# A change to a kernel

A Trainium2 kernel in raw Bass. Each change is traced through the code before it is run; then its result is given, and at the end why.

## The inputs

From the reference program:

~~~python
D_MODEL = 2048
BATCH = 1
SEQ = 256
DEPTH = 2
D_MIX = D_MODEL
EPS = 1e-6
SWA_HEAD_DIM = 64
SWA_HEADS = D_MIX // 2 // SWA_HEAD_DIM
SWA_KV_HEADS = 4
SWA_GROUP = SWA_HEADS // SWA_KV_HEADS
SWA_WIDTH = SWA_HEADS * SWA_HEAD_DIM
SWA_KV_WIDTH = SWA_KV_HEADS * SWA_HEAD_DIM
WINDOW = 128
ROT_DIM = SWA_HEAD_DIM // 4
ROPE_THETA = 500000.0
SG_WIDTH = D_MIX // 4
SG_GROUPS = 8
SG_GROUP_DIM = SG_WIDTH // SG_GROUPS
SG_CHUNK = 128
GLA_HEADS = 4
GLA_WIDTH = D_MIX // 4
GLA_DV = GLA_WIDTH // GLA_HEADS
GLA_DK = GLA_DV // 2
GLA_KEY_WIDTH = GLA_HEADS * GLA_DK
GLA_GATE_RANK = 16
GLA_GATE_TAU = 16.0
GLA_CHUNK = 64
IN_SIZES = (SWA_WIDTH, SWA_KV_WIDTH, SWA_KV_WIDTH,
            SG_WIDTH, SG_WIDTH,
            GLA_KEY_WIDTH, GLA_KEY_WIDTH, GLA_WIDTH,
            GLA_GATE_RANK,
            D_MIX)
IN_PROJ_WIDTH = SWA_WIDTH + 2 * SWA_KV_WIDTH + 2 * SG_WIDTH + 2 * GLA_KEY_WIDTH + GLA_WIDTH + GLA_GATE_RANK + D_MIX
HEAD_DIM = 128
N_HEADS_A = 12
def setup_inputs(seed=0):
    out = dict(first_inputs(seed))
    for name, value in second_inputs(seed + 1).items():
        if name != "x":
            out[name + "_2"] = value
    return out
def setup_inputs(seed=0):
    import zlib
    import numpy as np
    out = dict(_drawn_inputs(seed))
    spreads = {}
    factors = {'b_mod': 3.039,
     'g_post': 2.669,
     'swa_sinks': 8.0,
     'sg_b': 2.745,
     'sg_ln_g': 7.812,
     'sg_ln_b': 32.957,
     'gla_b_gate': 3.918,
     'gla_norm_g': 3.744,
     'b_forget_2': 64.0,
     'b_gate_2': 59.376,
     'w_up_a_2': 5.097,
     'w_up_b_2': 2.948}
    for name, (base, spread) in spreads.items():
        noise = np.random.default_rng([zlib.crc32(name.encode()), seed]).standard_normal(out[name].shape)
        drawn = base * np.exp(spread * noise) if base else spread * noise
        out[name] = __import__('jax').numpy.asarray(drawn.astype(out[name].dtype))
    for name, factor in factors.items():
        out[name] = (out[name] * factor).astype(out[name].dtype)
    return out
~~~

## The kernel

This version passes the check below. Parts that the changes do not touch are left out, as marked.

~~~python
from contextlib import ExitStack
import numpy as np
import concourse.bass as bass
from concourse import mybir
F32 = mybir.dt.float32
F32R = mybir.dt.float32r
U32 = mybir.dt.uint32
I32 = mybir.dt.int32
ACT = mybir.ActivationFunctionType
ALU = mybir.AluOpType
AX = mybir.AxisListType
P = 128
SEQ = 256
TB = SEQ // P
D = 2048
KT = D // P
CW = 512
NCW = D // CW
GK = 2
SLOTS = 4
LINE = 128
NEG = -1.0e30
DEPTH = 2
# ... lines 24 to 26 left out
HPG = CW // HD
NGRP = 2 * NH2 // HPG
KT_UP = W2 // P
ALPHA = float((2 * DEPTH) ** 0.25)
# ... lines 31 to 43 left out
    for kind, _ in chunks:
# ... lines 45 to 91 left out
    raw, whi, wlo = rings
# ... lines 93 to 95 left out
    def sb(name, shape, dt=F32):
        return ctx.enter_context(nc.sbuf_tensor(name, shape, dt))
    def sem(name):
        return ctx.enter_context(nc.semaphore(name))
# ... lines 100 to 106 left out
    qT = sb("qT", [P, HPG, SEQ])
    kT = sb("kT", [P, HPG, SEQ])
# ... lines 109 to 134 left out
    eps = sb("eps", [P, 1])
    s_hi = sem("c_hi")
    s_lo = sem("c_lo")
    s_used = sem("c_used")
    s_acc = [sem(f"c_acc{i}") for i in range(2)]
    s_tfull = sem("c_tfull")
    s_thi = sem("c_thi")
    s_tfree = [sem(f"c_tfree{i}") for i in range(2)]
# ... lines 143 to 163 left out
    s_xn = sem("c_xn")
    s_xnp = sem("c_xnp")
    s_half = sem("c_half")
# ... lines 167 to 180 left out
    def multiplied(l, c):
        return s_used, at(l, GRAN2, SLOTS + FIRST2[c] + granules2(c))
    def acc_read(l, c):
        return s_acc[c % 2], at(l, nch // 2, c // 2 + 2)
# ... lines 185 to 188 left out
    def copied(l, name):
        return s_tfree[FILL2[name] % 2], at(l, NF2 // 2, FILL2[name] // 2 + 2)
    def filled(l, name):
        return s_tfull, at(l, NF2, FILL2[name] + 1)
    def bank_t(name):
        return psT[FILL2[name] % 2]
# ... lines 195 to 208 left out
        for i, (tb, start, width) in enumerate(PIECES):
# ... lines 210 to 237 left out
            def hi(n, l=l):
                act.wait_ge(s_w[n % SLOTS], at(l, 16 * GRAN2 // SLOTS, 16 * (n // SLOTS + 1)))
                act.wait_ge(s_used, at(l, GRAN2, n + 1))
                act.activation(whi[:, n % SLOTS, :], raw[:, n % SLOTS, :], ACT.Copy).then_inc(s_hi, 1)
# ... lines 242 to 334 left out
            def link(ins):
                links[0] += 1
                ins.then_inc(s_self, 1)
                dve.wait_ge(s_self, links[0])
            def lo(n, l=l):
                dve.wait_ge(s_hi, at(l, GRAN2, n + 1))
                dve.tensor_tensor(wlo[:, n % SLOTS, :], raw[:, n % SLOTS, :], whi[:, n % SLOTS, :].bitcast(F32),
                                  ALU.subtract).then_inc(s_lo, 1)
# ... lines 343 to 371 left out
            def gained(start, width, l):
                cols = slice(start, start + width)
                dve.wait_ge(s_xs, at(l, TB, TB))
                link(dve.tensor_tensor(x[:, :, cols], x[:, :, cols],
                                       gb[:, 0, cols].unsqueeze(1).broadcast_to([P, TB, width]), ALU.mult))
                return dve.tensor_tensor(x[:, :, cols], x[:, :, cols],
                                         gb[:, 1, cols].unsqueeze(1).broadcast_to([P, TB, width]), ALU.add)
# ... lines 379 to 567 left out
            def fill(name):
                i = FILL2[name]
                pe.wait_ge(s_tfree[i % 2], at(l, NF2 // 2, i // 2 + 1))
                kind, bank = name[0], bank_t(name)
                if kind in "xyaqk":
                    if kind == "x":
                        if name[1] < 2 * NV2:
                            pe.wait_ge(s_xn, at(l, 2 * NV2, name[1] + 1))
                        else:
                            pe.wait_ge(s_xnp, at(l, 2 * (NCW - NV2), name[1] - 2 * NV2 + 1))
                        src, col = x, 2 * P * name[1]
                    elif kind == "y":
                        pe.wait_ge(s_y, at(l, NCW, name[1] // 2 + 1))
                        src, col = y, 2 * P * name[1]
                    elif kind == "a":
                        pe.wait_ge(s_att, at(l, TB * NGRP, TB * (name[1] + 1)))
                        src, col = z, 2 * P * name[2]
                    else:
                        if name[1] < 3:
                            pe.wait_ge(s_rope, at(l, NGRP, 2 * name[1] + 1 + (kind == "k")))
                        else:
                            pe.wait_ge(*acc_read(l, group_chunk(name[1]) + (kind == "k")))
                        src, col = stage, 2 * P * name[2]
                    if name in (("x", 0), ("x", 1)):
                        for k in range(4):
                            t = pe.transpose(bank[:, k * P:(k + 1) * P], x[:, name[1], k * P:(k + 1) * P], ident[:])
                    else:
                        for k in range(2):
                            for tb in range(TB):
                                t = pe.transpose(bank[:, k * SEQ + tb * P:k * SEQ + (tb + 1) * P],
                                                 src[:, tb, col + k * P:col + (k + 1) * P], ident[:])
                else:
                    pe.wait_ge(s_exp, at(l, 3 * NGRP, 3 * name[1] + name[2] + 1))
                    for k in range(4):
                        t = pe.transpose(bank[:, k * P:(k + 1) * P], prob[:, name[2], k * P:(k + 1) * P], ident[:])
                t.then_inc(s_tfull, 1)
# ... lines 604 to 636 left out
            def accumulate(c, g, order):
                ahead, alow = (ahi, alo) if CHUNKS2[c][0] == "u" else (xhi, xlo)
                products = ((ahead, whi), (alow, whi), (ahead, wlo))
                n = FIRST2[c] + g
                for q, k, tb in order:
                    a, b = products[q]
                    kk = GK * g + k
                    m = pe.matmul(acc[c % 2][:, tb, :], a[:, kk, tb * P:(tb + 1) * P],
                                  b[:, n % SLOTS, k * CW:(k + 1) * CW], start=(kk == 0 and q == 0),
                                  stop=(kk == GK * granules2(c) - 1 and q == 2))
                return m
# ... lines 648 to 651 left out
            def one_row(c, g, tb):
                n = FIRST2[c] + g
                if tb == 0:
                    high(n)
                accumulate(c, g, [(q, k, tb) for q in (0, 1) for k in range(GK)])
                if tb == 0:
                    low(n)
                return accumulate(c, g, [(2, k, tb) for k in range(GK)])
            def leading():
                fill(("x", 0))
                if l == 0:
                    fill(("x", 1))
                pe.wait_ge(*copied(l, ("x", 0)))
                pe.wait_ge(s_acc[0], at(l, nch // 2, 1))
                for g in range(LEAD):
                    one_row(0, g, 0)
                    if g == 0 and l:
                        fill(("x", 1))
                pe.wait_ge(*copied(l, ("x", 1)))
                for g in range(LEAD):
                    one_row(0, g, 1).then_inc(s_used, 1)
                    if g == 0:
                        fill(("x", 2))
            def closing():
                c = nch - 1
                last = range(granules2(c) - CLOSING[l], granules2(c))
                for tb in range(TB):
                    for g in last:
                        m = one_row(c, g, tb)
                        if tb == 1:
                            m.then_inc(s_used, 1)
                        elif g == last[-1]:
                            m.then_inc(s_half, 1)
# ... lines 685 to 732 left out
        for kind, j in CHUNKS2:
# ... lines 734 to 742 left out
A_HEADS = 16
A_HD = 64
A_W = A_HEADS * A_HD
A_KV = 4
A_KVW = A_KV * A_HD
# ... lines 748 to 750 left out
S_W = D // 4
# ... lines 752 to 755 left out
G_DK = 64
G_KW = G_HEADS * G_DK
# ... lines 758 to 764 left out
CHUNKS1 = [("gqk", A_W + 2 * A_KVW + 2 * S_W), ("gv", A_W + 2 * A_KVW + 2 * S_W + 2 * G_KW), ("kv", A_W),
# ... lines 766 to 769 left out
GPC = KT // GK
NCH1 = len(CHUNKS1) + NCW
GRAN1 = NCH1 * GPC
R_OUT = len(CHUNKS1) * GPC
# ... lines 774 to 778 left out
AHEAD = SLOTS - 1
TOGETHER = (4, 3)
def place(l, r):
    n = TOGETHER[l]
    return (r % n, r // n) if r < n * GPC else divmod(r, GPC)
def done(l, c):
    return max(r for r in range(GRAN1) if place(l, r)[0] == c) + 1
EARLY = 2 * KT
LATE = [(0, 2, kt, half) for kt in range(KT) for half in range(2)]
LATE += [(1, third, kt, half) for kt in range(KT) for third in range(2) for half in range(2)]
LATE += [(1, 2, kt, half) for kt in range(KT) for half in range(2)]
# ... lines 790 to 795 stand in the diff
    steps += [(1, 21 + 2 * i) for i in range(32)]
    return {step: i for i, step in enumerate(steps)}
LATE_AT = late_steps()
assert sorted(LATE_AT.values()) == list(range(len(LATE)))
SCALED = [max(i for i, m in enumerate(LATE) if m[:2] == (1, 1) and m[2] == 2 * j + 1) for j in range(GPC)]
GATED = [max(i for i, m in enumerate(LATE) if m[:2] == (l, 2)) for l in range(DEPTH)]
# ... lines 802 to 819 left out
def ring_uses(item):
    if item in ITEM:
        return ITEM[item] // RING + 1 + (R_RING // SLOTS if ITEM[item] % RING < SLOTS else 0)
    return item[1] // SLOTS + 1
def h_fill(l, r):
    c, g = place(l, r)
# ... lines 826 to 836 stand in the diff
        out += [("ak", l, 0), ("ak", l, 1)]
    if r in (39, 46):
        out += [("aq", l, (r - 39) // 7, 0), ("aq", l, (r - 39) // 7, 1)]
    for grp, b in enumerate(R_SWA):
# ... lines 841 to 874 left out
FILL1 = {name: i for i, name in enumerate(n for s in STEPS1 for n in fills1(*s))}
UNIT1 = {name: i for i, name in enumerate(n for s in STEPS1 for n in units1(*s))}
def first_block(nc, ctx, x, rings, ps, dram, ident, s_next=None):
    raw, whi, wlo = rings
# ... lines 879 to 881 left out
    def sb(name, shape, dt=F32):
        return ctx.enter_context(nc.sbuf_tensor(name, shape, dt))
    def sem(name):
        return ctx.enter_context(nc.semaphore(name))
    hhi = sb("hhi", [P, KT, SEQ], F32R)
    hlo = sb("hlo", [P, KT, SEQ], F32R)
# ... lines 888 to 890 left out
    gain = sb("gain", [P, D])
    stage = sb("b_stage", [P, TB, CW])
    zt = sb("zt", [P, TB, CW])
    scr = sb("scr", [P, 6, CW])
    rt = sb("rt", [P, CW])
    av = sb("av", [P, TB, A_KVW])
    kT = sb("b_kT", [P, A_KV, SEQ])
    qT = sb("b_qT", [P, A_HEADS // 2, SEQ])
# ... lines 899 to 905 left out
    one = sb("b_one", [P, 1])
# ... lines 907 to 922 left out
    shift = sb("shift", [P, DEPTH, KT])
    scale = sb("scale", [P, DEPTH, KT])
# ... lines 925 to 933 left out
    sq = sb("sq", [P, TB, NCW])
    rms = sb("rms", [P, 2, TB])
    gsq = sb("gsq", [P, 2, TB, G_HEADS])
    stats = sb("b_stats", [P, TB, 6])
    mv = sb("b_mv", [P, TB, 2])
# ... lines 939 to 944 stand in the diff
    s_used = sem("b_used")
    s_acc = [sem(f"b_acc{i}") for i in range(2)]
    s_tfull = sem("b_tfull")
    s_thi = sem("b_thi")
    s_tfree = [sem(f"b_tfree{i}") for i in range(2)]
# ... lines 950 to 963 left out
    s_mcol = sem("b_mcol")
# ... lines 965 to 972 left out
    s_sq = sem("b_sq")
    s_half = sem("b_half")
    s_osq = sem("b_osq")
    s_ssum = sem("b_ssum")
    s_rms = sem("b_rms")
    s_xn = sem("b_xn")
    s_h = sem("b_h")
# ... lines 980 to 991 left out
    s_var = sem("b_var")
    s_std = sem("b_std")
# ... lines 994 to 999 stand in the diff
    lnr = sgl[:, 1, :].rearrange("p (a n) -> p a n", a=2)
    gv = gain[:, 0:TB * CW].rearrange("p (b n) -> p b n", b=TB)
    gqT, gkT = gain[:, TB * CW:(TB + 1) * CW], gain[:, (TB + 1) * CW:(TB + 2) * CW]
    kk = scr[:, 4:6, :]
    qq = [y[:, :, (2 + i) * CW:(3 + i) * CW] for i in range(2)]
    xT = [qT[:].rearrange("p h t -> p (h t)"), gain[:]]
    big = [mraw[:].rearrange("p a n -> p (a n)"), scr[:, 0:4, :].rearrange("p a n -> p (a n)"),
           sgl[:].rearrange("p a n -> p (a n)"), y[:, 0, :], y[:, 1, :]]
# ... lines 1008 to 1016 stand in the diff
    def chunk(l, name):
        return l * NCH1 + (len(CHUNKS1) + name if isinstance(name, int) else C1[name])
    def multiplied(c):
        l, k = divmod(c, NCH1)
        return s_used, GRAN1 * l + done(l, k)
    def split(n):
        return s_lo, n + 1
# ... lines 1024 to 1028 left out
    def bank_a(c):
        return quad[c % NCH1] if outside(c) else acc[turn(c) % 2]
    def acc_sem(c):
        return s_four[c % NCH1 - 2] if outside(c) else s_acc[turn(c) % 2]
    def acc_read(c):
        return acc_sem(c), c // NCH1 + 1 if outside(c) else turn(c) // 2 + 1
    def acc_free(c):
        return acc_sem(c), c // NCH1 if outside(c) else turn(c) // 2
# ... lines 1037 to 1042 left out
    def filled(name):
        return s_tfull, FILL1[name] + 1
    def copied(name):
        return s_tfree[FILL1[name] % 2], FILL1[name] // 2 + 1
    def bank_t(name):
        return psT[FILL1[name] % 2]
    def split_index(name):
        return GPC * (2 * name[1] + (name[0] == "y")) + name[2]
# ... lines 1051 to 1059 left out
        kind, i = item
# ... lines 1061 to 1082 left out
        for tb in range(TB):
# ... lines 1084 to 1143 left out
    def _(act):
        def hi(n):
            act.wait_ge(*landed(("w", n)))
            if n >= SLOTS:
                act.wait_ge(s_used, n - SLOTS + 1)
            act.activation(whi[:, n % SLOTS, :], slot(("w", n)), ACT.Copy).then_inc(s_hi, 1)
        def fill_copy(name, dst, rows=P, n=CW):
            act.wait_ge(*filled(name))
            act.activation(dst, bank_t(name)[0:rows, 0:n], ACT.Copy).then_inc(s_tfree[FILL1[name] % 2], 1)
        def fill_hi(name):
            if name[0] == "h":
                _, l, i = name
                if l == 0:
                    act.wait_ge(s_mcol, i + 1)
                else:
                    act.wait_ge(*filled(name))
                    act.wait_ge(s_mcol, GPC + i + 1)
                if i >= 2:
                    act.wait_ge(s_h, GPC * l + i - 1)
                src = zt[:, i % 2, :]
                for k in range(2):
                    kt, cols = 2 * i + k, slice(k * SEQ, (k + 1) * SEQ)
                    last = act.activation(src[:, cols], (bank_t(name) if l else xT_of(i))[:, cols], ACT.Identity,
                                          scale=scale[:, l, kt:kt + 1], bias=shift[:, l, kt:kt + 1])
                if l:
                    last.then_inc(s_tfree[FILL1[name] % 2], 1)
                else:
                    last.then_inc(s_aff, 1)
                act.wait_ge(*(copied(name) if l else (s_aff, i + 1)))
            else:
                act.wait_ge(*filled(name))
                act.wait_ge(s_used, GRAN1 * name[1] + R_OUT - GPC + y_tile(name[2]) // GK + 1)
# ... lines 1176 to 1223 stand in the diff
                    act.wait_ge(s_ang, 1)
                    act.activation(cs[:].rearrange("p a b n -> p (a b n)"),
                                   ang[:, 0:2].rearrange("p a b n -> p (a b n)"), ACT.Sin).then_inc(s_trig, 1)
                if R_OUT <= r < R_OUT + GPC:
                    fill_hi(("y", l, r - R_OUT))
                if r == R_CG - 5 + 4 * (1 - l):
                    act.wait_ge(s_par, 16 * n_par * (l + 1))
                    act.activation(wghi[:], wg[:], ACT.Copy).then_inc(s_wg, 1)
                if r == done(l, C1["gqk"]) + 3:
                    c = chunk(l, "gqk")
                    act.wait_ge(*multiplied(c))
                    act.activation(stage[:, :, 0:G_KW], bank_a(c)[:, :, 0:G_KW], ACT.Copy, scale=G_DK ** -0.5)
                    act.activation(stage[:, :, G_KW:], bank_a(c)[:, :, G_KW:], ACT.Copy).then_inc(acc_sem(c), 1)
# ... lines 1237 to 1290 left out
                for grp, b in enumerate(R_SWA):
                    if 5 <= r - b <= 7:
# ... lines 1293 to 1297 left out
                        for i in range(n):
                            p = act.activation(scr[:, u, i * w:(i + 1) * w], scr[:, u, i * w:(i + 1) * w], ACT.Exp,
                                               bias=mx[:, u, i:i + 1], accum_out=den[:, min(u, 1), h0 + i:h0 + i + 1])
# ... lines 1301 to 1317 left out
                if r in (R_GO + 3, R_GO + 4):
                    tb = r - R_GO - 3
                    act.wait_ge(*filled(("go", l, tb)))
                    act.activation(y[:, tb, 3 * CW:], bank_t(("go", l, tb))[:], ACT.Copy)\
                        .then_inc(s_tfree[FILL1["go", l, tb] % 2], 1)
# ... lines 1323 to 1326 left out
                if r in R_Z:
                    i = R_Z.index(r)
                    c = chunk(l, f"z{Z_ORDER[i]}")
                    act.wait_ge(*multiplied(c))
                    if i == 0:
                        act.wait_ge(*filled(("sg", l, 1)))
                    else:
# ... lines 1334 to 1348 stand in the diff
        def link(ins):
            links[0] += 1
            ins.then_inc(s_self, 1)
            dve.wait_ge(s_self, links[0])
        def lo(n):
            dve.wait_ge(s_hi, n + 1)
            dve.tensor_tensor(wlo[:, n % SLOTS, :], slot(("w", n)), whi[:, n % SLOTS, :].bitcast(F32),
                              ALU.subtract).then_inc(s_lo, 1)
        def fill_lo(name):
            dve.wait_ge(s_thi, split_index(name) + 1)
            if name[0] == "h":
                k, src = 2 * name[2], zt[:, name[2] % 2, :]
                signal = s_h
            else:
                k, src = y_tile(name[2]), bank_t(name)[:]
# ... lines 1364 to 1366 left out
        def tile(n):
            dve.wait_ge(s_m[n % len(big)], 16 * (n // len(big) + 1))
            kt, third = n // 2, 1 - n % 2
            dve.scalar_tensor_tensor(out=big[n % len(big)], in0=big[n % len(big)], scalar=1.0, in1=crow[:], op0=ALU.mult,
                                     op1=ALU.mult, accum_out=mcol[:, third, kt, 0:1]).then_inc(s_macc, 1)
        def late(i):
            _, third, kt, part = LATE[i]
            dve.wait_ge(*landed(("m", i)))
            dve.scalar_tensor_tensor(out=slot(("m", i)), in0=slot(("m", i)), scalar=1.0,
                                     in1=crow[:, part * MOD_W:(part + 1) * MOD_W], op0=ALU.mult, op1=ALU.mult,
                                     accum_out=mcol[:, third, kt, part:part + 1]).then_inc(s_macc, 1)
        def summed(third, kts):
            link(dve.tensor_tensor(mcol[:, third, kts, 0], mcol[:, third, kts, 0], mcol[:, third, kts, 1], ALU.add))
        def columns_of(l, j):
# ... lines 1381 to 1390 left out
            link(dve.scalar_tensor_tensor(out=scale[:, l, kts], in0=mcol[:, 1, kts, 0], scalar=1.0,
                                          in1=mbias[:, l, 1, kts], op0=ALU.add, op1=ALU.add))
            dve.tensor_tensor(scale[:, l, kts], scale[:, l, kts], gpre[:, l, kts], ALU.mult).then_inc(s_mcol, 1)
        def gate_columns(l):
            if l:
                dve.wait_ge(*copied(("gt", l - 1)))
            dve.wait_ge(s_macc, EARLY + GATED[l] + 1)
# ... lines 1398 to 1425 stand in the diff
            t1, t2 = v4[:, :, :, 0:half], v4[:, :, :, half:ROT]
            n = TB * heads * half
# ... lines 1428 to 1469 left out
        def angles():
# ... lines 1471 to 1489 left out
            dve.tensor_scalar(a, t, -1.0, float(np.pi / 2), ALU.mult, ALU.add).then_inc(s_ang, 1)
        dve.memset(ones[:], 1.0).then_inc(s_mem, 1)
        dve.memset(eps[:], EPS).then_inc(s_mem, 1)
# ... lines 1493 to 1510 stand in the diff
                        tile(n)
                    columns_of(0, r // 4)
# ... lines 1513 to 1519 stand in the diff
                if l == 0 and h_fill(l, r) is not None:
# ... lines 1521 to 1528 stand in the diff
                if r == R_CG + 6:
                    name = ("gl", l)
                    flat = la[:].rearrange("p b n -> p (b n)")
                    dve.wait_ge(*unit_full(name))
                    dve.tensor_tensor(la[:], bank_s(name)[:].rearrange("p (b n) -> p b n", b=TB),
                                      gbias[:].unsqueeze(1).broadcast_to([P, TB, G_KW]), ALU.add)\
# ... lines 1535 to 1537 left out
                    dve.tensor_tensor(zt[:, 0, :], zt[:, 0, :], flat, ALU.min).then_inc(s_neg, 1)
# ... lines 1539 to 1546 left out
                for i in range(-1, len(LEVELS)):
# ... lines 1548 to 1555 left out
                    if r == (R_LEVEL + 6 + 3 * i if i >= 0 else R_LEVEL + 1):
                        for odd in range(2):
# ... lines 1558 to 1560 left out
                            if i == 0:
                                dst = stx[:].rearrange("p (k o) t -> p k o t", o=2)[:, :, odd, :]
# ... lines 1563 to 1623 left out
                if r in (68, 69):
                    tb = r - 68
                    name = ("sg", l, tb)
                    dve.wait_ge(*filled(name))
                    dve.tensor_tensor(rt[:].rearrange("p (g e) -> p g e", e=S_GD),
                                      bank_t(name)[:].rearrange("p (g e) -> p g e", e=S_GD),
                                      sgb[:].unsqueeze(2).broadcast_to([P, S_G, S_GD]), ALU.add)\
                        .then_inc(s_tfree[FILL1[name] % 2], 1)
                    dve.wait_ge(*copied(name))
                    link(dve.tensor_tensor(y[:, tb, 2 * CW:3 * CW], y[:, tb, 2 * CW:3 * CW], rt[:], ALU.mult))
                if r - 1 in R_Z:
                    j = Z_ORDER[R_Z.index(r - 1)]
                    dve.wait_ge(*acc_read(chunk(l, f"z{j}")))
# ... lines 1637 to 1643 stand in the diff
                    if i in GATED:
# ... lines 1645 to 1661 stand in the diff
        pe.wait_ge(s_c, 16)
        for j in range(NCW):
            t = pe.matmul(quad[j // TB][:, j % TB, :], ones[0:1, :], crow[0:1, j * CW:(j + 1) * CW], start=True, stop=True)
        t.then_inc(s_crow, 1)
        pe.wait_ge(s_ident, 16)
        def fill(name):
            i, bank, kind, l = FILL1[name], bank_t(name), name[0], name[1]
            need(pe, (s_tfree[i % 2], i // 2))
            if kind == "x":
                for tb in range(TB):
                    pe.wait_ge(s_x[tb], 16)
                pe.wait_ge(s_xn, NCW)
                for k in range(2):
                    for tb in range(TB):
# ... lines 1676 to 1681 stand in the diff
                pe.wait_ge(s_xn, NCW * l + name[2] // 2 + 1)
                src, cols = y, [P * (2 * name[2] + k) for k in range(2)]
            elif kind == "y":
                pe.wait_ge(s_ym, NCW * l + name[2] // 2 + 1)
                src, cols = y, [P * (y_tile(name[2]) + k) for k in range(2)]
            elif kind in ("gq", "gk"):
                pe.wait_ge(*acc_read(chunk(l, "gqk")))
                src, cols = stage, [(kind == "gk") * G_KW + k * P for k in range(2)]
            elif kind == "ak":
                pe.wait_ge(s_rope, 3 * l + 1)
                src, cols = kk, [P * (2 * name[2] + k) for k in range(2)]
            elif kind == "gt":
                pe.wait_ge(s_gcol, l + 1)
                pe.transpose(bank[0:KT, 0:P], gcol[:], ident[:]).then_inc(s_tfull, 1)
                return
            elif kind == "aq":
                pe.wait_ge(s_rope, 3 * l + 2 + name[2])
                src, cols = qq[name[2]], [P * (2 * name[3] + k) for k in range(2)]
# ... lines 1700 to 1749 left out
        def unit(name):
# ... lines 1751 to 1763 left out
            elif kind == "sc":
# ... lines 1765 to 1780 left out
                for k, (kcol, qcol) in enumerate(spans):
                    for half, out in enumerate((bank, pair_bank)):
                        rows = slice(half * G_DK, (half + 1) * G_DK)
# ... lines 1784 to 1787 left out
            elif kind == "s":
                _, _, grp, tb, odd = name
# ... lines 1790 to 1792 left out
                if tb == 0:
                    if grp == 0:
                        for k in range(2):
                            pe.wait_ge(*copied(("ak", l, k)))
                    for k in range(2):
                        pe.wait_ge(*copied(("aq", l, grp // 2, k)))
                w = (tb + 1) * P
                for i in range(2):
                    for half, out in enumerate((bank, bank_s(("s", l, grp, tb, 1)))):
                        rows = slice(half * A_HD, (half + 1) * A_HD)
                        m = pe.matmul(out[:, i * w:(i + 1) * w], qT[rows, 2 * grp + i, tb * P:(tb + 1) * P],
                                      kT[rows, grp, 0:w], start=True, stop=True)
# ... lines 1805 to 1811 stand in the diff
            if (l, r) == (0, R_CG):
                for i in (2, 3):
                    pe.wait_ge(*acc_read(i))
            for name in fills1(l, r):
                fill(name)
            for name in units1(l, r):
                unit(name)
# ... lines 1819 to 1852 stand in the diff
    half = ROT // 2
    inv = np.float32(500000.0) ** (-(np.arange(half, dtype=np.float32) * np.float32(2.0 / ROT)))
    s, t = np.arange(P)[:, None], np.arange(P)[None, :]
# ... lines 1856 to 1860 left out
        after = (t // (2 * m)) * 2 * m + m
# ... lines 1862 to 1916 left out
def program(nc, dram):
    with ExitStack() as ctx:
        def sb(name, shape, dt=F32):
            return ctx.enter_context(nc.sbuf_tensor(name, shape, dt))
        sb("border", [P, LINE // 4 * 3])
        x = sb("x", [P, TB, D])
        ident = sb("ident", [P, P])
        rings = (sb("raw", [P, SLOTS, GK * CW]), sb("whi", [P, SLOTS, GK * CW], F32R),
                 sb("wlo", [P, SLOTS, GK * CW], F32R))
        acc = [ctx.enter_context(nc.psum_tensor(f"acc{i}", [P, TB, CW], F32)) for i in range(2)]
        psT = ctx.enter_context(nc.psum_tensor("psT", [P, TB, CW], F32))
        psS = ctx.enter_context(nc.psum_tensor("psS", [P, TB, CW], F32))
# ... lines 1929 to 1933 left out
def kernel(x, c, positions, w_mod, b_mod, g_pre, g_post, w_in, w_out, swa_sinks, sg_w, sg_b, sg_ln_g, sg_ln_b,
# ... lines 1935 to 1944 left out
    dram = {name: nc.dram_tensor(f"in_{name}", a.shape, mybir.dt.from_np(a.dtype), kind="ExternalInput").ap()
            for name, a in arrays.items()}
    dram["out"] = nc.dram_tensor("out_x", (SEQ, D), F32, kind="ExternalOutput").ap()
    dram["gate"] = nc.dram_tensor("gate_rows", (D,), F32).ap()
    dram["cum"] = nc.dram_tensor("cum_rows", (NH2, SEQ), F32).ap()
# ... lines 1950 to 1952 left out
~~~

## The check

Each version is built for the chip and then run in the instruction-level simulator with its race detector on. The run must end, and the outputs must be finite and agree with the reference within bounds. A version can fail by a data race, a semaphore race, a deadlock, NaN or inf, wrong values, a read of memory that it has not written, or a refusal by the build. The simulator fills memory that was never written with NaN and refuses most reads of bytes that still belong to an earlier tile. The race detector takes semaphore waits and drains, with what follows from them, as order. Queue order serves between TensorE's matmuls and transposes, except in the row-tile case below; on another engine it does not order a compute instruction's write after an earlier compute instruction's read, whatever the distance. It also counts as data races, when nothing orders them, two engines on one PSUM bank and 32-partition quadrant, reads included; two matmuls from different row tiles of one tiling mode into one bank and quadrant; and two Pool instructions in which different Q7 cores both read or both write the same 16 partitions, the cores being counted from each operand's start partition. A wait on an engine's compute instruction covers its earlier compute instructions. Most reads of SBUF or PSUM bytes last written under another tensor's name are refused, padding included.

## Change 1, to the kernel above

~~~diff
--- before.py
+++ after.py
@@ -790,6 +790,9 @@
 R_RING = TOGETHER[0] * GPC
 R_FULL = (62, 63, 64, 70, 71, 77, 99, 119)
 RING = SLOTS + 2
+CLOSE1 = 2
+LEAD1 = AHEAD
+QUARTER = GK * P
 def late_steps():
     steps = [(0, r) for r in range(R_RING, GRAN1) if r not in R_FULL]
     steps += [(1, 1 + i) for i in range(16)]
@@ -826,11 +829,11 @@
     return g if c == 0 else None
 def h_steps(l, r):
     n = TOGETHER[l]
-    return [r // n + 2] if l and r % n == 0 and r // n + 2 < GPC else []
+    return [r // n + 1] if l and r and r % n == 0 and r // n + 1 < GPC else []
 def fills1(l, r):
     if r < 0:
         return [("x", 0, i) for i in range(GPC)]
-    out = [("h", l, i) for i in ([0, 1] if l and r == 0 else []) + h_steps(l, r)]
+    out = [("hr", l, 0), ("hr", l, 1), ("h", l, 1)] if l and r == 0 else [("h", l, i) for i in h_steps(l, r)]
     if r == 34:
         out += [("gq", l), ("gk", l)]
     if r == 37:
@@ -939,6 +942,10 @@
     diag = sb("diag", [P, TB, P])
     lstd = sb("lstd", [P, 2, TB])
     eps = sb("b_eps", [P, 1])
+    cross = sb("cross", [P, TB, 2, NCW])
+    crosses = sb("crosses", [P, TB, 2])
+    ssq = sb("ssq", [P, TB])
+    rms_in = sb("rms_in", [P, 2, TB])
     s_w = [sem(f"b_w{i}") for i in range(RING)]
     s_hi = sem("b_hi")
     s_lo = sem("b_lo")
@@ -994,6 +1001,11 @@
     s_vn = sem("b_vn")
     s_ym = sem("b_ym")
     s_xd = sem("b_xd")
+    s_yq = sem("b_yq")
+    s_qsq = sem("b_qsq")
+    s_xa = sem("b_xa")
+    s_rhi = sem("b_rhi")
+    s_rlo = sem("b_rlo")
     s_self = sem("b_self")
     block = ctx.enter_context(nc.Block())
     sgw = sgl[:, 0, :].rearrange("p (g n) -> p g n", n=P)
@@ -1008,9 +1020,9 @@
     quad = [acc[0], acc[1], ps_s, ps_t]
     def xT_of(i):
         return xT[i // 4][:, (i % 4) * CW:(i % 4 + 1) * CW]
-    def junk(l):
-        tile = scr[:].rearrange("p a n -> p (a n)") if l else y[:, 0, :]
-        return tile.bitcast(mybir.dt.bfloat16)
+    junk = scr[:].rearrange("p a n -> p (a n)").bitcast(mybir.dt.bfloat16)
+    junk_q = qT[:].rearrange("p h t -> p (h t)").bitcast(mybir.dt.bfloat16)
+    junk_c = kT[:].rearrange("p h t -> p (h t)")
     def need(eng, sv):
         if sv[1] > 0:
             eng.wait_ge(*sv)
@@ -1176,48 +1188,67 @@
                 src = bank_t(name)[:]
             k = 2 * name[2] if name[0] == "h" else y_tile(name[2])
             act.activation(hhi[:, k:k + 2, :], src.rearrange("p (k t) -> p k t", k=2), ACT.Copy).then_inc(s_thi, 1)
-        def root(n):
-            act.wait_ge(s_ssum, n + 1)
-            act.activation(rms[:, 0, :], rms[:, 1, :], ACT.Sqrt, scale=1.0 / D, bias=eps[:, 0:1]).then_inc(s_rms, 1)
-        def x_squares(l):
-            for j in range(NCW):
-                if l:
-                    act.wait_ge(s_xd, NCW * (l - 1) + j + 1)
-                for tb in range(TB):
-                    last = act.activation(junk(l)[:, (TB * j + tb) * CW:(TB * j + tb + 1) * CW],
-                                          x[:, tb, j * CW:(j + 1) * CW], ACT.Square, accum_out=sq[:, tb, j:j + 1])
-                last.then_inc(s_sq, 1)
-        def out_chunk(l, j):
-            c = chunk(l, j)
+        def root(n, dst, src):
+            act.wait_ge(s_ssum, n)
+            act.activation(dst, src, ACT.Sqrt, scale=1.0 / D, bias=eps[:, 0:1]).then_inc(s_rms, 1)
+        def fill_hi_row(tb):
+            name, cols = ("hr", 1, tb), slice(tb * P, (tb + 1) * P)
+            act.wait_ge(*filled(name))
+            act.wait_ge(s_mcol, GPC + 1)
+            src = zt[:, 0, :].rearrange("p (k t) -> p k t", k=2)[:, :, cols]
+            bank = bank_t(name).rearrange("p (k t) -> p k t", k=2)[:, :, cols]
+            for k in range(GK):
+                last = act.activation(src[:, k, :], bank[:, k, :], ACT.Identity, scale=scale[:, 1, k:k + 1],
+                                      bias=shift[:, 1, k:k + 1])
+            last.then_inc(s_tfree[FILL1[name] % 2], 1)
+            act.wait_ge(*copied(name))
+            act.activation(hhi[:, 0:GK, cols], src, ACT.Copy).then_inc(s_thi if tb else s_rhi, 1)
+        def normalise(j, start, stop):
+            act.wait_ge(s_xd, j + 1)
             for tb in range(TB):
-                if tb == 0 and j == NCW - 1:
-                    act.wait_ge(s_half, l + 1)
-                else:
-                    act.wait_ge(*multiplied(c))
-                k = TB * j + tb
-                act.activation(junk(1)[:, k * CW:(k + 1) * CW], bank_a(c)[:, tb, :], ACT.Square,
-                               accum_out=sq[:, tb, j:j + 1]).then_inc(s_osq, 1)
+                last = act.activation(y[:, tb, start:stop], x[:, tb, start:stop], ACT.Identity,
+                                      scale=rms_in[:, 1, tb:tb + 1])
+            last.then_inc(s_xn, 1)
+        def out_squares(l, j, tb):
+            k = TB * j + tb
+            act.activation(junk[:, k * CW:(k + 1) * CW], bank_a(chunk(l, j))[:, tb, :], ACT.Square,
+                           accum_out=sq[:, tb, j:j + 1]).then_inc(s_osq, 1)
+        def gained_squares(j, tb):
+            k = TB * j + tb
+            return act.activation(junk_q[:, k * CW:(k + 1) * CW], y[:, tb, j * CW:(j + 1) * CW], ACT.Square,
+                                  accum_out=cross[:, tb, 1, j:j + 1])
+        def turn_rows(l):
+            act.activation(one[:], eps[:, 0:1], ACT.Sqrt)
+            for tb in range(TB):
+                act.wait_ge(*(multiplied(chunk(l, NCW - 1)) if tb else (s_half, l + 1)))
+                out_squares(l, NCW - 1, tb)
+                if (l, tb) == (0, 1):
+                    fill_hi_row(0)
+                root(2 + 2 * TB * l + (2 - l) * tb, rms[:, 0, tb:tb + 1], rms[:, 1, tb:tb + 1])
+                if l == 0:
+                    act.wait_ge(s_yq, tb + 1)
+                    gained_squares(NCW - 1, tb).then_inc(s_qsq, 1)
+                    root(3 + 2 * tb, rms_in[:, 0, tb:tb + 1], ssq[:, tb:tb + 1])
         act.wait_ge(s_mem, 2)
         act.wait_ge(s_x[0], 16)
-        act.activation(qT[:].rearrange("p h t -> p (h t)").bitcast(mybir.dt.bfloat16)[:, 0:D], x[:, 0, :], ACT.Square, accum_out=rms[:, 1, 0:1]).then_inc(s_sq, NCW)
+        act.activation(qT[:].rearrange("p h t -> p (h t)").bitcast(mybir.dt.bfloat16)[:, 0:D], x[:, 0, :], ACT.Square, accum_out=ssq[:, 0:1]).then_inc(s_sq, 1)
         act.wait_ge(s_crow, 1)
         for j in range(NCW):
             bank = quad[j // TB][:, j % TB, :]
             t = act.activation(crow[:, j * CW:(j + 1) * CW], bank, ACT.Silu)
         t.then_inc(s_silu, 1)
-        act.wait_ge(s_sq, NCW)
-        root(0)
+        act.wait_ge(s_sq, 1)
+        root(1, rms[:, 0, :], ssq[:])
         for i in range(GPC):
             fill_copy(("x", 0, i), xT_of(i))
         for l in range(DEPTH):
-            if l:
-                x_squares(l)
-                root(2 * l)
             for r in range(GRAN1):
-                if l and h_fill(l, r) is not None:
+                if l and h_fill(l, r):
                     fill_hi(("h", l, h_fill(l, r)))
                 if l == 0 or r >= AHEAD:
                     hi(GRAN1 * l + r)
+                if l and r in (1, 4, 7):
+                    normalise(1 + r // 3, CW * (1 + r // 3), CW * (2 + r // 3))
                 if l == 0 and r in [1] + list(range(2 * TOGETHER[0] - 1, TOGETHER[0] * GPC, TOGETHER[0])):
                     fill_hi(("h", l, r // TOGETHER[0]))
                 if (l, r) == (0, 24):
@@ -1334,15 +1365,27 @@
                         act.wait_ge(s_ym, NCW * l + i)
                     act.activation(stage[:], bank_a(c)[:], ACT.Silu).then_inc(acc_sem(c), 1)
                 if r >= R_OUT + GPC and (r - R_OUT) % GPC == 3:
-                    out_chunk(l, (r - R_OUT) // GPC - 1)
+                    j = (r - R_OUT) // GPC - 1
+                    act.wait_ge(*multiplied(chunk(l, j)))
+                    for tb in range(TB):
+                        out_squares(l, j, tb)
+                if l == 0 and r >= R_OUT + GPC and (r - R_OUT) % GPC == 6:
+                    j = (r - R_OUT) // GPC - 1
+                    act.wait_ge(*acc_read(chunk(l, j)))
+                    for tb in range(TB):
+                        gained_squares(j, tb)
                 if r == R_GATE[l] + AHEAD:
                     need(act, (s_gbuf, 16 * l))
                     fill_copy(("gt", l), grow[:], KT, P)
-            for r in range(AHEAD if l + 1 < DEPTH else 0):
-                hi(GRAN1 * (l + 1) + r)
-            act.activation(one[:], eps[:, 0:1], ACT.Sqrt)
-            out_chunk(l, NCW - 1)
-            root(2 * l + 1)
+            if l + 1 < DEPTH:
+                for r in range(CLOSE1):
+                    hi(GRAN1 * (l + 1) + r)
+            turn_rows(l)
+            if l + 1 < DEPTH:
+                for r in range(CLOSE1, LEAD1):
+                    hi(GRAN1 * (l + 1) + r)
+                fill_hi_row(1)
+                normalise(0, QUARTER, CW)
     @block.vector
     def _(dve):
         links = [0]
@@ -1398,28 +1441,76 @@
             summed(2, slice(0, KT))
             link(dve.tensor_tensor(gcol[:], mcol[:, 2, :, 0], mbias[:, l, 2, :], ALU.add))
             dve.tensor_tensor(gcol[:], gcol[:], gpost[:, l, :], ALU.mult).then_inc(s_gcol, 1)
-        def inverse_root(n):
-            dve.wait_ge(s_rms, n + 1)
-            link(dve.reciprocal(rms[:, 1, :], rms[:, 0, :]))
-        def row_squares(l):
-            dve.wait_ge(s_sq, NCW * (l + 1))
-            dve.tensor_reduce(rms[:, 1, :], sq[:], AX.X, ALU.add).then_inc(s_ssum, 1)
-        def normalise(j):
+        def inverse_root(n, dst, src):
+            dve.wait_ge(s_rms, n)
+            link(dve.reciprocal(dst, src))
+        def gained(l, j, tb):
             cols = slice(j * CW, (j + 1) * CW)
-            for tb in range(TB):
-                last = dve.tensor_scalar(y[:, tb, cols], x[:, tb, cols], rms[:, 1, tb:tb + 1], None, ALU.mult)
-            last.then_inc(s_xn, 1)
-        def gained(l, j):
+            return dve.tensor_tensor(y[:, tb, cols], bank_a(chunk(l, j))[:, tb, :], gain[:, cols], ALU.mult)
+        def crossed(j, tb):
             cols = slice(j * CW, (j + 1) * CW)
+            return dve.scalar_tensor_tensor(out=junk_c[:, tb * CW:(tb + 1) * CW], in0=x[:, tb, cols], scalar=2.0,
+                                            in1=y[:, tb, cols], op0=ALU.mult, op1=ALU.mult,
+                                            accum_out=cross[:, tb, 0, j:j + 1])
+        def out_chunk(l, j):
             c = chunk(l, j)
             for tb in range(TB):
                 dve.wait_ge(s_osq, TB * (NCW * l + j) + tb + 1)
-                if (j, tb) == (NCW - 1, TB - 1):
-                    dve.tensor_reduce(rms[:, 1, :], sq[:], AX.X, ALU.add).then_inc(s_ssum, 1)
                 if (j, tb) == (0, 0):
                     dve.wait_ge(s_gain, 16 * (l + 1))
-                last = dve.tensor_tensor(y[:, tb, cols], bank_a(c)[:, tb, :], gain[:, cols], ALU.mult)
+                last = gained(l, j, tb)
             last.then_inc(acc_sem(c), 1)
+            if l == 0:
+                dve.wait_ge(*acc_read(c))
+                for tb in range(TB):
+                    last = crossed(j, tb)
+                link(last)
+        def added(tb, start, stop):
+            cols = slice(start, stop)
+            return dve.scalar_tensor_tensor(out=x[:, tb, cols], in0=y[:, tb, cols], scalar=rms[:, 1, tb:tb + 1],
+                                            in1=x[:, tb, cols], op0=ALU.mult, op1=ALU.add)
+        def fill_lo_row(tb):
+            cols = slice(tb * P, (tb + 1) * P)
+            dve.wait_ge(*((s_thi, split_index(("h", 1, 0)) + 1) if tb else (s_rhi, 1)))
+            dve.tensor_tensor(hlo[:, 0:GK, cols], zt[:, 0, :].rearrange("p (k t) -> p k t", k=2)[:, :, cols],
+                              hhi[:, 0:GK, cols].bitcast(F32), ALU.subtract).then_inc(s_h if tb else s_rlo, 1)
+        def turn_row(l, tb):
+            c = chunk(l, NCW - 1)
+            dve.wait_ge(s_osq, TB * (NCW * l + NCW - 1) + tb + 1)
+            dve.tensor_reduce(rms[:, 1, tb:tb + 1], sq[:, tb, :], AX.X, ALU.add).then_inc(s_ssum, 1)
+            gained(l, NCW - 1, tb).then_inc(s_yq, 1)
+            dve.wait_ge(s_yq, TB * l + tb + 1)
+            if l:
+                inverse_root(2 + 2 * TB + tb, rms[:, 1, tb:tb + 1], rms[:, 0, tb:tb + 1])
+                for j in range(NCW):
+                    last = added(tb, j * CW, (j + 1) * CW)
+                if tb == 0:
+                    link(last)
+                else:
+                    last.then_inc(acc_sem(c), 1)
+                return
+            ins = crossed(NCW - 1, tb)
+            if tb == 0:
+                link(ins)
+            else:
+                ins.then_inc(acc_sem(c), 1)
+                dve.wait_ge(*acc_read(c))
+                fill_lo_row(0)
+            dve.wait_ge(s_qsq, tb + 1)
+            link(dve.tensor_reduce(crosses[:, tb, :], cross[:, tb, :, :], AX.X, ALU.add))
+            inverse_root(2 + 2 * tb, rms[:, 1, tb:tb + 1], rms[:, 0, tb:tb + 1])
+            link(dve.scalar_tensor_tensor(out=crosses[:, tb, 0:1], in0=crosses[:, tb, 1:2], scalar=rms[:, 1, tb:tb + 1],
+                                          in1=crosses[:, tb, 0:1], op0=ALU.mult, op1=ALU.add))
+            dve.scalar_tensor_tensor(out=ssq[:, tb:tb + 1], in0=crosses[:, tb, 0:1], scalar=rms[:, 1, tb:tb + 1],
+                                     in1=ssq[:, tb:tb + 1], op0=ALU.mult, op1=ALU.add).then_inc(s_ssum, 1)
+            link(added(tb, 0, QUARTER))
+            inverse_root(3 + 2 * tb, rms_in[:, 1, tb:tb + 1], rms_in[:, 0, tb:tb + 1])
+            dve.tensor_scalar(y[:, tb, 0:QUARTER], x[:, tb, 0:QUARTER], rms_in[:, 1, tb:tb + 1], None, ALU.mult)\
+                .then_inc(s_xa, 1)
+        def rest_added(start, stop):
+            for tb in range(TB):
+                last = added(tb, start, stop)
+            last.then_inc(s_xd, 1)
         def rope(src, heads):
             half = ROT // 2
             v4 = src.rearrange("p b (h e) -> p b h e", e=A_HD)
@@ -1493,18 +1584,13 @@
         dve.wait_ge(s_mem, 2)
         dve.wait_ge(s_x[1], 16)
         dve.scalar_tensor_tensor(out=gain[:], in0=x[:, 1, :], scalar=1.0, in1=x[:, 1, :], op0=ALU.mult, op1=ALU.mult,
-                                 accum_out=rms[:, 1, 1:2]).then_inc(s_ssum, 1)
-        inverse_root(0)
+                                 accum_out=ssq[:, 1:2]).then_inc(s_ssum, 1)
+        inverse_root(1, rms[:, 1, :], rms[:, 0, :])
         dve.wait_ge(s_ident, 16)
         for tb in range(TB):
             dve.tensor_scalar(diag[:, tb, :], ident[:], rms[:, 1, tb:tb + 1], None, ALU.mult).then_inc(s_xn, NCW // TB)
         dve.wait_ge(s_silu, 1)
         for l in range(DEPTH):
-            if l:
-                row_squares(l)
-                inverse_root(2 * l)
-                for j in range(2):
-                    normalise(j)
             for r in range(GRAN1):
                 if l == 0 and h_fill(l, r) is not None:
                     for n in range(4 * (r // 4), 4 * (r // 4) + 4):
@@ -1513,7 +1599,7 @@
                 if (l, r) == (0, 10):
                     dve.wait_ge(s_const, 48)
                     angles()
-                if l and h_fill(l, r) is not None:
+                if l and h_fill(l, r):
                     fill_lo(("h", l, h_fill(l, r)))
                 if l == 0 or r >= AHEAD:
                     lo(GRAN1 * l + r)
@@ -1521,8 +1607,8 @@
                     fill_lo(("h", l, h_fill(l, r)))
                 if R_OUT <= r < R_OUT + GPC:
                     fill_lo(("y", l, r - R_OUT))
-                if l and r in (2, 4):
-                    normalise(1 + r // 2)
+                if l and r in (2, 5):
+                    rest_added(CW * (2 + r // 3), CW * (3 + r // 3))
                 if r == R_CG - 4 + 4 * (1 - l):
                     dve.wait_ge(s_wg, 2 * l + 1)
                     dve.tensor_tensor(wglo[:], wg[:], wghi[:].bitcast(F32), ALU.subtract).then_inc(s_wg, 1)
@@ -1637,7 +1723,7 @@
                     dve.tensor_tensor(y[:, :, j * CW:(j + 1) * CW], y[:, :, j * CW:(j + 1) * CW], stage[:], ALU.mult)\
                         .then_inc(s_ym, 1)
                 if r >= R_OUT + GPC and (r - R_OUT) % GPC == 3:
-                    gained(l, (r - R_OUT) // GPC - 1)
+                    out_chunk(l, (r - R_OUT) // GPC - 1)
                 if (l, r) in LATE_AT:
                     i = LATE_AT[l, r]
                     late(i)
@@ -1645,17 +1731,17 @@
                         gate_columns(GATED.index(i))
                     if i in SCALED:
                         columns_of(1, SCALED.index(i))
-            for r in range(AHEAD if l + 1 < DEPTH else 0):
-                lo(GRAN1 * (l + 1) + r)
-            gained(l, NCW - 1)
-            inverse_root(2 * l + 1)
-            dve.wait_ge(*acc_read(chunk(l, NCW - 1)))
-            for j in range(NCW):
-                cols = slice(j * CW, (j + 1) * CW)
-                for tb in range(TB):
-                    last = dve.scalar_tensor_tensor(out=x[:, tb, cols], in0=y[:, tb, cols], scalar=rms[:, 1, tb:tb + 1],
-                                                    in1=x[:, tb, cols], op0=ALU.mult, op1=ALU.add)
-                last.then_inc(s_xd, 1)
+            if l + 1 < DEPTH:
+                for r in range(CLOSE1):
+                    lo(GRAN1 * (l + 1) + r)
+            for tb in range(TB):
+                turn_row(l, tb)
+            if l + 1 < DEPTH:
+                for r in range(CLOSE1, LEAD1):
+                    lo(GRAN1 * (l + 1) + r)
+                fill_lo_row(1)
+                rest_added(QUARTER, CW)
+                rest_added(CW, 2 * CW)
     @block.tensor
     def _(pe):
         pe.wait_ge(s_mem, 2)
@@ -1676,6 +1762,14 @@
                         kt = 2 * name[2] + k
                         t = pe.matmul(bank[:, k * SEQ + tb * P:k * SEQ + (tb + 1) * P], x[:, tb, kt * P:(kt + 1) * P],
                                       diag[:, tb, :], start=True, stop=True)
+                t.then_inc(s_tfull, 1)
+                return
+            if kind == "hr":
+                tb = name[2]
+                pe.wait_ge(s_xa, tb + 1)
+                for k in range(GK):
+                    t = pe.transpose(bank[:, k * SEQ + tb * P:k * SEQ + (tb + 1) * P], y[:, tb, k * P:(k + 1) * P],
+                                     ident[:])
                 t.then_inc(s_tfull, 1)
                 return
             if kind == "h":
@@ -1805,7 +1899,54 @@
                         if half == 0 and i == 1:
                             m.then_inc(s_sfull, 1)
             m.then_inc(s_sfull, 1)
+        products = ((hhi, whi), (hlo, whi), (hhi, wlo))
+        def accumulate(l, r, order):
+            c, g = place(l, r)
+            gc, n = NCH1 * l + c, GRAN1 * l + r
+            for q, k, tb in order:
+                a, b = products[q]
+                kt = (y_tile(g) if c >= len(CHUNKS1) else GK * g) + k
+                m = pe.matmul(bank_a(gc)[:, tb, :], a[:, kt, tb * P:(tb + 1) * P], b[:, n % SLOTS, k * CW:(k + 1) * CW],
+                              start=(g == 0 and k == 0 and q == 0),
+                              stop=(g == GPC - 1 and k == GK - 1 and q == 2))
+            return m
+        def one_row(l, r, tb):
+            n = GRAN1 * l + r
+            if tb == 0:
+                pe.wait_ge(s_hi, n + 1)
+            accumulate(l, r, [(q, k, tb) for q in (0, 1) for k in range(GK)])
+            if tb == 0:
+                pe.wait_ge(*split(n))
+            return accumulate(l, r, [(2, k, tb) for k in range(GK)])
+        def closing(l):
+            rows = range(GRAN1 - CLOSE1, GRAN1)
+            for r in rows:
+                m = one_row(l, r, 0)
+            m.then_inc(s_half, 1)
+            for r in rows:
+                one_row(l, r, 1).then_inc(s_used, 1)
+        def leading():
+            fill(("hr", 1, 0))
+            pe.wait_ge(s_rlo, 1)
+            for r in range(LEAD1):
+                need(pe, acc_free(NCH1 + place(1, r)[0]))
+                if r == LEAD1 - 1:
+                    fill(("hr", 1, 1))
+                one_row(1, r, 0)
+            pe.wait_ge(s_h, GPC + 1)
+            for r in range(LEAD1):
+                one_row(1, r, 1).then_inc(s_used, 1)
+                if r == 0:
+                    fill(("h", 1, 1))
         for l, r in STEPS1:
+            if l and r < LEAD1:
+                if r == 0:
+                    leading()
+                continue
+            if r >= GRAN1 - CLOSE1:
+                if r == GRAN1 - CLOSE1:
+                    closing(l)
+                continue
             if (l, r) == (0, 3):
                 for i in (GPC - 2, GPC - 1):
                     pe.wait_ge(*copied(("x", 0, i)))
@@ -1819,34 +1960,19 @@
             if r < 0:
                 continue
             c, g = place(l, r)
-            gc = NCH1 * l + c
             if c == 0:
                 pe.wait_ge(s_h, GPC * l + g + 1)
             if r >= R_OUT and c == len(CHUNKS1):
                 pe.wait_ge(*copied(("y", l, g)))
             if g == 0:
-                need(pe, acc_free(gc))
+                need(pe, acc_free(NCH1 * l + c))
             if (l, r) == (0, 0):
                 pe.wait_ge(s_silu, 1)
             n = GRAN1 * l + r
             pe.wait_ge(s_hi, n + 1)
-            products = ((hhi, whi), (hlo, whi), (hhi, wlo))
-            steps = [(q, k, tb) for q in (0, 1) for k in range(GK) for tb in range(TB)]
-            steps += [(2, k, tb) for k in range(GK) for tb in range(TB)]
-            if r == GRAN1 - 1:
-                steps = [(q, k, tb) for tb in range(TB) for q in range(3) for k in range(GK)]
-            for i, (q, k, tb) in enumerate(steps):
-                if q == 2 and all(p < 2 for p, _, _ in steps[:i]):
-                    pe.wait_ge(*split(n))
-                a, b = products[q]
-                kt = (y_tile(g) if c >= len(CHUNKS1) else GK * g) + k
-                tile = slice(tb * P, (tb + 1) * P)
-                m = pe.matmul(bank_a(gc)[:, tb, :], a[:, kt, tile], b[:, n % SLOTS, k * CW:(k + 1) * CW],
-                              start=(g == 0 and k == 0 and q == 0),
-                              stop=(g == GPC - 1 and k == GK - 1 and q == 2))
-                if r == GRAN1 - 1 and (q, k, tb) == (2, GK - 1, 0):
-                    m.then_inc(s_half, 1)
-            m.then_inc(s_used, 1)
+            accumulate(l, r, [(q, k, tb) for q in (0, 1) for k in range(GK) for tb in range(TB)])
+            pe.wait_ge(*split(n))
+            accumulate(l, r, [(2, k, tb) for k in range(GK) for tb in range(TB)]).then_inc(s_used, 1)
 def y_tile(i):
     return (CW // P) * Z_ORDER[i // 2] + GK * (i % 2)
 def first_constants():
~~~

### Trace

1. Hunks in order.
 - `CLOSE1`, `LEAD1`, `QUARTER` = 2, 3, 256.
 - `h_steps`/`fills1`: layer 1 prefetches `h` one step later. Step 0 fills `hr0, hr1, h1`.
 - New SBUF `cross`, `crosses`, `ssq`, `rms_in` (64+16+8+16 bytes per partition), and five semaphores.
 - `junk` on `scr`, `junk_q` on `qT`, `junk_c` on `kT`.
 - ACT: `root(n,dst,src)`, `fill_hi_row`, `normalise`, `out_squares`, `gained_squares`, `turn_rows`. `x_squares` goes.
 - ACT loop: `normalise` at r=1,4,7, squares at offsets 3 and 6, new tail.
 - DVE: `gained`, `crossed`, `added`, `turn_row`, `rest_added`. `row_squares` and the old tail go.
 - PE: `hr` fill, `closing`, `leading`, skipped steps, shared `accumulate`.

2. Sizes. The widths give 11 input chunks, so `NCH1`=15, `GRAN1`=120, `R_OUT`=88. `place(1,r)` for r=0,1,2 is (0,0),(1,0),(2,0): three chunks, all g=0. Every leading granule therefore reads only k-tiles 0 and 1, which are what the two `hr` fills provide.

3. Do `s_ssum` and `s_rms` match? Start: DVE increments `s_ssum` to 1, `root(1)` makes `s_rms` 1. Layer 0, row 0: the reduce gives 2, `root(2)`; the `ssq` update gives 3, `root(3)`. Row 1: 4 and 5, with n = 2+2·1 and 3+2. Layer 1: n = 2+4+tb = 6, 7, and `inverse_root(2 + 2 * TB + tb)` is also 6, 7. All agree.

4. Is the algebra right? `cross[..,0,j]` sums 2xy and `cross[..,1,j]` sums y². The two operations give ssq + r(2xy + r·y²), the square sum of x+ry. `ssq` was first written by an ACT `accum_out` (column 0) and a DVE one (column 1), over the whole unmodified x. Every slot of `cross` has a writer: j=0..2 at ACT r=102,110,118 and DVE r=99,107,115; j=3 in the turn. `s_qsq` covers ACT's earlier squares, and `link` covers DVE's.

5. Scratch. `junk_q` needs 8·512=4096 bf16 and `qT` is 8·256 fp32, an exact fit. `junk_c` needs 1024 fp32 and `kT` has 4·256. Could PE still read either one? The attention matmuls precede the output matmuls. ACT waits `multiplied`, while DVE waits `s_osq`, which follows it. Layer 1's `aq`/`ak` fills cover 2048 and 1024 columns before the scores read them.

6. Closing banks. Chunk 14 has turn 12 if chunks 2 and 3 of layer 0 are the outside ones, so it lies in `acc[0]`. Its two rows occupy different 2 KiB banks. Row 0's last matmul raises `s_half`; ACT squares bank 0 while PE writes bank 1. DVE reads each bank only after that row's `s_osq`. The PSUM page of the Trainium skill warns that two engines colliding in one bank and quadrant is an error, reads included; these waits separate them.

7. Does `leading` overwrite an accumulator too early? Chunk 15 is turn 13, `acc[1]`, and needs `s_acc[1]`≥6. Chunk 16 is turn 14, `acc[0]`, needing 7, whose seventh increment comes from `crossed(3,1)` after `gained` read the bank. The wait stands before each `one_row`.

8. Can the row handoff deadlock? DVE row 0 needs ACT's `root(2)`, squares and `root(3)`, all issued before ACT's row 1. It ends with `s_xa`=1. PE fills `hr0`; ACT, after `multiplied` and the row-1 squares, runs `fill_hi_row(0)`, raising `s_rhi`. DVE row 1 has its `s_osq`, releases `acc[0]`, then runs `fill_lo_row(0)`, raising `s_rlo`. PE needs `s_rlo`, weights 120 and 121 (split before the turn), then fills `hr1` on `s_xa`=2, which depends on ACT's `root(4)` and `root(5)` but not on weight 122. ACT next does `hi(122)` on `s_used`≥119, met by `closing`. No cycle.

9. Could writing `hhi` tiles 0–1 race with `closing`, which reads `hhi` as y? `fill_hi_row(0)` follows `multiplied(chunk(l, 3))`, completion of the last matmul. The `hlo` write follows `s_rhi`. Closed.

10. Counters around `h`. `s_thi`: 16 from layer 0, and `hr1` makes 17 = `split_index(("h",1,0))+1`. `s_h`: 8, then `fill_lo_row(1)` makes 9, which `leading` waits for and which guards `zt[:,0]` for i=2. `s_mcol`: `SCALED[0]`=39 lies in layer 0's 80 late steps; `SCALED[7]`=95 falls at (1,16), before h7 at ACT r=21. ACT's Identity-to-Copy dependency in `zt` is closed by `copied(name)`.

11. Deferred x and y. `rest_added` raises `s_xd` 1, 2 before layer 1, then 3 at r=2 and 4 at r=5. ACT's `normalise` needs 1 at the tail, and 2, 3, 4 at r=1, 4, 7. `s_xn` climbs 4 to 8; h1 wants 5, h2 and h3 6, h4 at PE r=9 wants 7, h6 at r=15 wants 8. ACT overwrites y only after DVE's `added` has read it. Its own older reads in `gained_squares` are covered through `s_qsq`, then `s_ssum`.

12. Fill order. PE issues `hr0, hr1, h1`, as `FILL1` lists them. h1 reuses `hr0`'s bank after ACT frees it; h2 at r=3 reuses `hr1`'s. ACT reads only the columns that its row's transposes wrote.

13. Ring. `hi(120)` and `hi(121)` need `s_used` 117 and 118, reached before `closing`. `lo` follows `s_hi`. Consumption order of 120–122 is unchanged, and the loop still starts at r=3.

14. Layer 1's tail: `s_yq` waits 3 and 4 order y before `added`; rows are disjoint. `s_xd` no longer rises there. Any unit or fill at skipped steps, and any reader of the final `s_xd`, would be in lines left out; the printed steps show none. The SBUF growth is about a hundred bytes.

15. Forecast: every count and handoff traced agrees. The riskiest access is the early overwrite of `hhi[:, 0:GK, cols]` while the output projection may still read it; `act.wait_ge(*(multiplied(chunk(l, NCW - 1)) if tb else (s_half, l + 1)))` at tb=1 closes it. A pass is expected.

Verdict before the run: it passes the check (chance of passing: 77 in 100).

### Result

The version passed the check. It also gave the right result on a Trainium2 chip.

## Why change 1 passed

A near version failed with a data race:

~~~text
PsumBankConflict: PSUM bank conflict (core 0): Activation READ(acc0) and the earlier DVE READ(acc0) both use PSUM bank 0, partitions 0-31, and nothing orders them: the earlier instruction is DVE instruction #506 and engine Activation is only synchronized with DVE instructions through #503.
Prior Instruction I-3229 : DVE TensorTensor wait:S[b_half]>=1 out=[dt.float32@b_y_set+1536:[[4096, 128], [1, 512]]] in=[dt.float32@acc0_set:[[1024, 128], [1, 512]], dt.float32@gain_set+1536:[[2048, 128], [1, 512]]] op=AluOpType.mult  update:S[b_yq]++1
[cut]
~~~

From that version to this one:

~~~diff
--- before.py
+++ after.py
@@ -1223,11 +1223,10 @@
                 act.wait_ge(*(multiplied(chunk(l, NCW - 1)) if tb else (s_half, l + 1)))
                 out_squares(l, NCW - 1, tb)
+                if (l, tb) == (0, 1):
+                    fill_hi_row(0)
+                root(2 + 2 * TB * l + (2 - l) * tb, rms[:, 0, tb:tb + 1], rms[:, 1, tb:tb + 1])
                 if l == 0:
-                    if tb:
-                        fill_hi_row(0)
                     act.wait_ge(s_yq, tb + 1)
                     gained_squares(NCW - 1, tb).then_inc(s_qsq, 1)
-                root(2 + 2 * TB * l + (2 - l) * tb, rms[:, 0, tb:tb + 1], rms[:, 1, tb:tb + 1])
-                if l == 0:
                     root(3 + 2 * tb, rms_in[:, 0, tb:tb + 1], ssq[:, tb:tb + 1])
         act.wait_ge(s_mem, 2)
@@ -1478,8 +1477,7 @@
         def turn_row(l, tb):
             c = chunk(l, NCW - 1)
-            dve.wait_ge(*(multiplied(c) if tb else (s_half, l + 1)))
-            gained(l, NCW - 1, tb).then_inc(s_yq, 1)
             dve.wait_ge(s_osq, TB * (NCW * l + NCW - 1) + tb + 1)
             dve.tensor_reduce(rms[:, 1, tb:tb + 1], sq[:, tb, :], AX.X, ALU.add).then_inc(s_ssum, 1)
+            gained(l, NCW - 1, tb).then_inc(s_yq, 1)
             dve.wait_ge(s_yq, TB * l + tb + 1)
             if l:
~~~

The riskiest spot is the last output chunk, where ACT squares a PSUM row and DVE multiplies the same row by the gain. Both read one bank, and the checker counts two engines' reads of one bank and quadrant as a conflict.

In this version `turn_row` first runs `dve.wait_ge(s_osq, TB * (NCW * l + NCW - 1) + tb + 1)`. That count is raised by the very `out_squares` instruction that reads the row, so `gained(l, NCW - 1, tb).then_inc(s_yq, 1)` starts only after ACT's read has completed.

In the near version `gained` stood before that wait. It waited only on `s_half` for row 0, or on `multiplied(c)` for row 1, the same conditions ACT waits on, so PE released both readers at once. The message shows this: the DVE multiply waits `S[b_half]>=1`, reads the acc0 tensor and raises `b_yq`, and ACT's read of acc0 is synchronized with DVE only through #503, not #506.

ACT's `root` also moved ahead of its `s_yq` wait. It needs only the reduce, which DVE now issues before `gained`, so the new order forms no cycle.

The trace in hindsight. The forecast was right. Step 6 decided it: it puts each bank's DVE read after that row's `s_osq`, the wait that the near version placed too late, and it cites the PSUM page's warning that reads collide too.

Step 15 ranks another access as riskiest, the `hhi` overwrite; its closing line holds, but the near version broke at the bank of step 6.

Recounted and true: `s_ssum` 1 to 7, `s_osq` waits 7 and 8 for layer 0's last chunk, `s_h` 9, `s_thi` 17, `s_xd` 1 to 4, `s_xn` 4 to 8. One detail is false: step 1 says that layer 1 prefetches `h` one step later, but with `n = TOGETHER[l]` = 3 each such fill moves three steps, h2 from r=0 to r=3, as step 12 has it; nothing in the forecast rests on it.

Step 6's turn numbers ("if chunks 2 and 3 of layer 0 are the outside ones") and step 14's unseen readers rest on left-out lines; the message confirms that the chunk lies in `acc[0]`, and the result settles the rest.

To carry over. When a change lets two engines read one PSUM bank after the same PE signal, check that one of them also waits on the other's completion, since the checker and the PSUM page of the Trainium skill both count read against read as a collision.
